# A change to a kernel

A Trainium2 kernel in Tile for eight cores. Each change is traced through the code before it is run; then its result is given, and at the end why.

## The inputs

From the reference program:

~~~python
D_MODEL = 1024
BATCH = 1
SEQ = 512
DEPTH = 2
GRID_W = 64
HEAD_DIM = 64
EPS = 1e-6
NA_HEADS = 6
NA_WIN_H = 8
NA_WIN_W = 16
A_WIDTH = NA_HEADS * HEAD_DIM
MLA_HEADS = 6
MLA_Q_RANK = 256
MLA_KV_RANK = 128
MLA_NOPE = 64
MLA_ROPE = 32
MLA_QK = MLA_NOPE + MLA_ROPE
MLA_V = 64
B_WIDTH = MLA_HEADS * MLA_V
ROPE_THETA = 10000.0
Q_BLOCK = 128
CONV_GROUPS = 4
CONV_CH = CONV_GROUPS * HEAD_DIM
CONV_W = 3
C_WIDTH = CONV_CH
D_MIX = A_WIDTH + B_WIDTH + C_WIDTH
IN_SIZES = (A_WIDTH, A_WIDTH, A_WIDTH, MLA_Q_RANK, MLA_KV_RANK, MLA_ROPE, C_WIDTH, C_WIDTH, C_WIDTH)
IN_COLS = sum(IN_SIZES)
N_EXPERTS = 16
EXPERT_FF = 1024
CAPACITY_FACTOR = 2
kernel_name = 'hybrid_natten_mla_shortconv_ec_moe'
_drawn_inputs = setup_float32
def setup_float32(seed: int = 0) -> dict:
    key = jax.random.key(0)
    ks = jax.random.split(key, 22)
    f32 = jnp.float32
    def nrm(k, shape, scale):
        return jax.random.normal(k, shape, f32) * scale
    def gain(k, shape):
        return 1.0 + 0.05 * jax.random.normal(k, shape, f32)
    res_scale = (2 * DEPTH) ** -0.5
    return {
        'x': nrm(ks[0], (BATCH, SEQ, D_MODEL), 1.0),
        'norm_mix': gain(ks[1], (DEPTH, D_MODEL)),
        'w_in': nrm(ks[2], (DEPTH, D_MODEL, IN_COLS), D_MODEL ** -0.5),
        'q_norm_a': gain(ks[3], (DEPTH, HEAD_DIM)),
        'k_norm_a': gain(ks[4], (DEPTH, HEAD_DIM)),
        'rpb': nrm(ks[5], (DEPTH, NA_HEADS, 2 * NA_WIN_H - 1, 2 * NA_WIN_W - 1), 0.1),
        'cq_norm': gain(ks[6], (DEPTH, MLA_Q_RANK)),
        'w_uq': nrm(ks[7], (DEPTH, MLA_Q_RANK, MLA_HEADS * MLA_QK), MLA_Q_RANK ** -0.5),
        'ckv_norm': gain(ks[8], (DEPTH, MLA_KV_RANK)),
        'w_ukv': nrm(ks[9], (DEPTH, MLA_KV_RANK, MLA_HEADS * (MLA_NOPE + MLA_V)), MLA_KV_RANK ** -0.5),
        'q_norm_b': gain(ks[10], (DEPTH, MLA_QK)),
        'k_norm_b': gain(ks[11], (DEPTH, MLA_QK)),
        'conv_w': nrm(ks[12], (DEPTH, CONV_W, CONV_CH), CONV_W ** -0.5),
        'out_norm': gain(ks[13], (DEPTH, D_MIX)),
        'w_out': nrm(ks[14], (DEPTH, D_MIX, D_MODEL), D_MIX ** -0.5 * res_scale),
        'norm_ffn': gain(ks[15], (DEPTH, D_MODEL)),
        'w_router': nrm(ks[16], (DEPTH, D_MODEL, N_EXPERTS), D_MODEL ** -0.5),
        'b_router': nrm(ks[17], (DEPTH, N_EXPERTS), 0.01),
        'w_gate': nrm(ks[18], (DEPTH, N_EXPERTS, D_MODEL, EXPERT_FF), D_MODEL ** -0.5),
        'w_up': nrm(ks[19], (DEPTH, N_EXPERTS, D_MODEL, EXPERT_FF), D_MODEL ** -0.5),
        'w_down': nrm(ks[20], (DEPTH, N_EXPERTS, EXPERT_FF, D_MODEL), EXPERT_FF ** -0.5),
    }
def setup_float32(seed=0):
    import zlib
    import numpy as np
    out = dict(_drawn_inputs(seed))
    spreads = {}
    factors = {'b_router': 22.387}
    for name, (base, spread) in spreads.items():
        noise = np.random.default_rng([zlib.crc32(name.encode()), seed]).standard_normal(out[name].shape)
        drawn = base * np.exp(spread * noise) if base else spread * noise
        out[name] = jnp.asarray(drawn.astype(out[name].dtype))
    for name, factor in factors.items():
        out[name] = (out[name] * factor).astype(out[name].dtype)
    return out
def setup_inputs():
    return {k: jnp.asarray(v).astype(jnp.bfloat16) for k, v in setup_float32(0).items()}
~~~

## The kernel

This version passes the check below. Parts that the changes do not touch are left out, as marked.

~~~python
import ml_dtypes
import numpy as np
import concourse.bass as bass
from concourse import mybir
F32 = mybir.dt.float32
BF = mybir.dt.bfloat16
ALU = mybir.AluOpType
AF = mybir.ActivationFunctionType
AX = mybir.AxisListType
ALL = ("core_a", "core_b", "hbm")
GROUPS = [list(range(8))]
NEG = -30000.0
EPS = 1e-6
NRING = 12
def input_shard_spec():
    s = (None, ALL, None, None)
    return {"w_gate": s, "w_up": s, "w_down": s, "conv_w": (None, None, ALL)}
def _consts():
    bfd = ml_dtypes.bfloat16
    p = np.arange(128)
    hi, lo = p // 64, p % 64
    ident = np.eye(128, dtype=np.float32)
# ... lines 23 to 32 left out
    J = (lo[:, None] == lo[None, :]).astype(np.float32)
    M0 = J * (hi[:, None] == 0)
    M1 = J * (hi[:, None] == 1)
    BO = (hi[:, None] == hi[None, :]).astype(np.float32)
    I2 = (lo[:, None] == np.arange(64)[None, :]).astype(np.float32)
    R = np.arange(8)
# ... lines 39 to 48 left out
    T = np.arange(4)[None, :] * 128 + p[:, None]
# ... lines 50 to 59 left out
def bc(ap, n):
    return ap.unsqueeze(len(ap.shape)).to_broadcast(list(ap.shape) + [n])
def kernel(tc, ins, outs):
    nc = tc.nc
    V, A, G, SP = nc.vector, nc.scalar, nc.gpsimd, nc.sync
# ... lines 65 to 72 left out
    hd = pid % 6
    cvD = [nc.dram_tensor(f"cvD{l}", [8, 32, 64], BF) for l in range(2)]
    def dap(name, off, dims):
        return bass.AP(ins[name], off, dims)
    def sync_dep(a, b):
        tc.add_manual_dep(a.ins, b.ins.name, mybir.DependencyInfo(mybir.DependencyClass.Sync, mybir.DependencyReason.DATA), reason="pace")
    with tc.sbuf_pool(name="sb", bufs=1) as sb, tc.sbuf_pool(name="wk", bufs=2) as wk, tc.sbuf_pool(name="f2p", bufs=4) as f2p, tc.sbuf_pool(name="rg", bufs=NRING) as rg, tc.psum_pool(name="pp", bufs=7) as pp, tc.psum_pool(name="pw", bufs=1) as pw:
        def ps(dt=F32):
            return pp.tile([128, 512 if dt == F32 else 1024], dt, name="ps", tag="ps")
        def f2(name):
            return f2p.tile([128, 512], F32, name=name, tag="f2")
        stream = []
        depth = [2]
        def wdma(out, in_):
            d = SP.dma_start(out=out, in_=in_)
            stream.append(d)
            if len(stream) > depth[0]:
                sync_dep(d, stream[-1 - depth[0]])
            return d
        ring = {}
# ... lines 93 to 98 left out
        def load_unit(u):
            w = rg.tile([128, 8, 512], BF, name="ring", tag="ring")
# ... lines 101 to 127 left out
            return ds
        def prefetch(n, gate=None):
            for _ in range(n):
                if nxt[0] < len(units):
                    ds = load_unit(units[nxt[0]])
                    if gate is not None:
                        for d in ds[:4]:
                            sync_dep(d, gate)
                        gate = None
                    nxt[0] += 1
        A.preload_act_table_set("natural_log_exp_and_others")
        xb = sb.tile([128, 512], BF, name="xb")
        xv = ins["x"][0].rearrange("(r n c) (h f) -> n h c r f", r=8, n=8, c=8, h=2)
        cf = sb.tile([128, cf_np.shape[1]], F32, name="cf")
        grow = sb.tile([128, 2, 2, 512], BF, name="grow")
        cbf = sb.tile([128, cbf_np.shape[1]], BF, name="cbf")
        A.dma_start(out=xb[0:64, :], in_=xv[bass.ds(pid, 1), 0].squeeze(0))
        A.dma_start(out=xb[64:128, :], in_=xv[bass.ds(pid, 1), 1].squeeze(0))
# ... lines 146 to 149 left out
        prm = sb.tile([32, 128], BF, name="prm")
        V.memset(prm[:], 0.0)
        prefetch(1)
        w16 = sb.tile([8, 2, 6, 248], BF, name="w16", tag="bigB")
        for l in range(2):
            SP.dma_start(out=w16[:, l], in_=dap("rpb", l * 2790, [[31, 8], [465, 6], [1, 248]]))
        oneh = sb.tile([8, 56], BF, name="oneh")
        SP.dma_start(out=oneh[:], in_=oneh_d[:, :])
        prefetch(1, gd)
        prc = sb.tile([6, 128], BF, name="prc")
        pq = sb.tile([128, 6], F32, name="pq")
        G.dma_start(out=prc[0:4, :], in_=ins["cq_norm"][:, :].rearrange("l (h p) -> (l h) p", p=128))
        G.dma_start(out=prc[4:6, :], in_=ins["ckv_norm"][:, :])
        wuq_b = sb.tile([128, 2, 2, 96], BF, name="wuq_b")
        for l in range(2):
            G.dma_start(out=wuq_b[:, l], in_=ins["w_uq"][l].rearrange("(k p) c -> p k c", p=128)[:, :, bass.ds(hd * 96, 96)])
        wukv = sb.tile([128, 2, 128], BF, name="wukv")
# ... lines 167 to 170 left out
        ropg = sb.tile([128, 2, 2, 32], BF, name="ropg")
        mask = sb.tile([128, 4, 256], BF, name="mask", tag="mask")
        prg = sb.tile([12, 128], BF, name="prg")
        def mid_params(gate):
            d = A.dma_start(out=prm[14:20, 0:32], in_=ins["conv_w"][:, :, :].rearrange("l t c -> (l t) c"))
            sync_dep(d, gate)
            A.dma_start(out=prm[20:24, :], in_=dap("out_norm", 768, [[1024, 2], [128, 2], [1, 128]]))
            d = SP.dma_start(out=rot[:, 0:256].rearrange("p (b c) -> p b c", b=4), in_=rot_d[:, :, :])
            sync_dep(d, gate)
            for i, nm in enumerate(("q_norm_b", "k_norm_b")):
                SP.dma_start(out=ropg[:, i], in_=dap(nm, 64, [[0, 128], [96, 2], [1, 32]]))
            SP.dma_start(out=mask[:], in_=mask_d[:, :, :])
        brow = sb.tile([128, 2, 16], BF, name="brow")
        wr = sb.tile([128, 2, 8, 16], BF, name="wr")
        idxrow = f2("idxrow")
        def late_params(gate):
            d = SP.dma_start(out=cf[:, 136:], in_=cf_d[:, 136:])
            sync_dep(d, gate)
            for l in range(2):
                for z in range(2):
                    SP.dma_start(out=prg[6 * l:6 * l + 6, z * 64:z * 64 + 64], in_=dap("out_norm", l * 1024 + z * 384, [[64, 6], [1, 64]]))
            SP.dma_start(out=brow[:], in_=dap("b_router", 0, [[0, 128], [16, 2], [1, 16]]))
            for l in range(2):
                SP.dma_start(out=wr[:, l], in_=ins["w_router"][l].rearrange("(k p) e -> p k e", p=128))
            for h in range(2):
                SP.dma_start(out=grow[h * 64:(h + 1) * 64, 1], in_=dap("norm_ffn", h * 512, [[0, 64], [1024, 2], [1, 512]]))
            SP.dma_start(out=idxrow[:], in_=idxrow_d[:, :])
        J = cf[:, 0:128]
        neps, sqn, e1, e64, e96, e256, e384, ec1 = (cf[:, 128 + i:129 + i] for i in range(8))
        identf = cf[:, 136:264]
        BO = cf[:, 264:392]
        M = [cf[:, 392:520], cf[:, 520:648]]
# ... lines 203 to 209 left out
        x = sb.tile([128, 512], F32, name="x")
        def allgather(out_ap, in_ap, pat, key="repeat"):
            with tc.collective(replica_groups=GROUPS, shared_outs=[out_ap], sems=1) as cc:
                inc = cc.remote_dma_broadcast_einops(out_ap, in_ap, remote_sem=cc.sems[0], **{key: pat})
                cc.wait_inc(cc.sems[0], inc if isinstance(inc, int) else 16, acquire=[out_ap])
        def rsq(out, in_, bias, scale=1.0):
            A.activation(out, in_, AF.Ln, bias=bias, scale=scale)
            return A.activation(out, out, AF.Exp, scale=-0.5)
        wps = pw.tile([128, 512], F32, name="warm")
# ... lines 219 to 221 left out
        class PE:
            @staticmethod
            def matmul(*a, **k):
                lastpe[0] = nc.tensor.matmul(*a, **k)
                return lastpe[0]
            @staticmethod
            def transpose(*a, **k):
                lastpe[0] = nc.tensor.transpose(*a, **k)
                return lastpe[0]
        T = PE
        def warm(n, after=None):
            with tc.issue_after(lastpe[0].ins):
                for i in range(n):
                    w = nc.tensor.matmul(wps[:], lhsT=ident, rhs=grow[:, 0].rearrange("p l f -> p (l f)")[:, 0:512], start=True, stop=True)
                    if after is not None and i == 0:
                        sync_dep(w, after)
            lastpe[0] = w
        def norm(gi, l, x):
            junk = wk.tile([128, 512], BF, name="junk", tag="junk")
            ss = wk.tile([128, 2], F32, name="ss", tag="ss")
            p = ps()
            np_ = 2 if (gi == 0 and l) else 1
            for h in range(np_):
                o = slice(h * 512 // np_, (h + 1) * 512 // np_)
                A.activation(junk[:, o], x[:, o], AF.Square, scale=1.0 / 32.0, accum_out=ss[:, h:h + 1])
                T.matmul(p[:, 0:1], lhsT=J, rhs=ss[:, h:h + 1], start=(h == 0), stop=(h == np_ - 1))
            if gi or l:
                warm(5)
            r = wk.tile([128, 1], F32, name="r", tag="r")
            rsq(r[:], p[:, 0:1], e1)
            hn = sb.tile([128, 512], BF, name="hn", tag="hn")
            V.scalar_tensor_tensor(out=hn[:], in0=x[:], scalar=r[:], in1=grow[:, gi, l, :], op0=ALU.mult, op1=ALU.mult)
            pt = ps(BF)
            for c in range(4):
                T.transpose(pt[:, c * 128:(c + 1) * 128], hn[:, c * 128:(c + 1) * 128], ident)
            hT = sb.tile([128, 4, 128], BF, name="hT", tag="hT")
            hTop[0] = V.tensor_copy(hT[:].rearrange("p c t -> p (c t)"), pt[:, 0:512])
            warm(2)
            return hn, hT
        def softmax(S, n, lsum, j):
            nm = wk.tile([128, 1], F32, name="nm", tag="nm")
            V.tensor_reduce(out=nm[:], in_=S[:, 0:n], axis=AX.X, op=ALU.max, negate=True)
            P = wk.tile([128, 512], BF, name="P", tag="P", bufs=3)
            lastexp[0] = A.activation(P[:, 0:n], S[:, 0:n], AF.Exp, bias=nm[:], accum_out=lsum[:, j:j + 1])
            return P
        X = sb.tile([128, 256], BF, name="Xc")
        V.memset(X[64:128, 0:128], 0.0)
        kTa = sb.tile([64, 640], BF, name="kTa")
        V.memset(kTa[:, 0:64], 0.0)
        V.memset(kTa[:, 576:640], 0.0)
        vx = sb.tile([128, 4, 64], BF, name="vx")
        V.memset(vx[0:64, 3], 0.0)
        V.memset(vx[64:128, 0], 0.0)
        up = sb.tile([32, 528], BF, name="up")
        V.memset(up[:, 0:1], 0.0)
        V.memset(up[:, 527:528], 0.0)
        pc = sb.tile([128, 32], F32, name="pc")
        pg = sb.tile([128, 12], F32, name="pg")
        gka = sb.tile([64, 2], F32, name="gka")
        gkb = sb.tile([96, 2], F32, name="gkb")
        gcv = sb.tile([128, 4], F32, name="gcv")
        dgw = sb.tile([32, 6, 32], BF, name="dgw")
        bob = sb.tile([128, 128], BF, name="bob")
        oneb = sb.tile([128, 128], BF, name="oneb")
        nind = sb.tile([128, 2], BF, name="nind")
        rope = sb.tile([128, 2, 2, 4, 64], F32, name="rope")
        wuq = sb.tile([128, 2, 2, 128], BF, name="wuq")
        w16t = sb.tile([8, 2, 47, 8], BF, name="w16t")
        V.memset(w16t[:], 0.0)
        biasM = sb.tile([128, 2, 4, 256], BF, name="biasM")
        tau = sb.tile([128, 8, 512], BF, name="tau")
        def derive_a():
            pt = ps(BF)
            T.transpose(pt[:, 0:6], prc[:], ident[0:6, 0:6])
            V.tensor_copy(pq[:], pt[:, 0:6])
            for l in range(2):
                for k in range(2):
                    A.activation(wuq[:, l, k, 0:96], wuq_b[:, l, k, :], AF.Copy, scale=pq[:, 2 * l + k:2 * l + k + 1])
                A.activation(wukv[:, l], wukv[:, l], AF.Copy, scale=pq[:, 4 + l:5 + l])
            wq4 = wuq[:].rearrange("p l k c -> p (l k) c")
            V.tensor_copy(wq4[:, :, 96:112], wq4[:, :, 80:96])
            V.tensor_copy(wq4[:, :, 112:128], wq4[:, :, 64:80])
        def derive_b():
            pt = ps(BF)
            T.transpose(pt[:, 0:32], prm[:], ident[0:32, 0:32])
            V.tensor_copy(pc[:], pt[:, 0:32])
            V.tensor_tensor(out=gka[:], in0=pc[0:64, 6:8], in1=pc[0:64, 8:10], op=ALU.mult)
            V.tensor_scalar(out=gka[:], in0=gka[:], scalar1=8.0, scalar2=None, op0=ALU.mult)
            V.memset(gkb[:], 96.0 ** 0.5)
            V.tensor_tensor(out=gkb[0:64, :], in0=pc[0:64, 10:12], in1=pc[0:64, 12:14], op=ALU.mult)
            V.tensor_scalar(out=gkb[0:64, :], in0=gkb[0:64, :], scalar1=96.0 ** 0.5, scalar2=None, op0=ALU.mult)
            V.tensor_scalar(out=gcv[:], in0=pc[:, 20:24], scalar1=16.0, scalar2=None, op0=ALU.mult)
            for t in range(3):
                G.tensor_tensor(out=dgw[:, t], in0=ident[0:32, 0:32], in1=pc[0:32, 14 + t:15 + t].to_broadcast([32, 32]), op=ALU.mult)
        def derive_rope(E, l):
            rv = rot[:, 0:256].rearrange("p (b c) -> p b c", b=4)
            if True:
                for i in range(2):
                    for o0, o1, i0, i1 in ((0, 32, 0, 32), (32, 48, 16, 32), (48, 64, 0, 16)):
                        E.tensor_tensor(out=rope[:, i, l, :, o0:o1], in0=rv[:, :, o0:o1], in1=ropg[:, i, l, i0:i1].unsqueeze(1).to_broadcast([128, 4, i1 - i0]), op=ALU.mult)
        def derive_c():
            pt = ps(BF)
            T.transpose(pt[:, 0:12], prg[:], ident[0:12, 0:12])
            V.tensor_scalar(out=pg[:], in0=pt[:, 0:12], scalar1=384.0 ** 0.5, scalar2=None, op0=ALU.mult)
            V.tensor_copy(bob[:], BO)
            V.memset(oneb[:], 1.0)
            for e in range(2):
                V.tensor_scalar(out=nind[:, e:e + 1], in0=M[e][:, 0:1], scalar1=0.0, scalar2=None, op0=ALU.mult)
                V.memset(nind[e * 64:e * 64 + 64, e:e + 1], -1.0)
        def derive_d():
            for t in range(3, 6):
                G.tensor_tensor(out=dgw[:, t], in0=ident[0:32, 0:32], in1=pc[0:32, 14 + t:15 + t].to_broadcast([32, 32]), op=ALU.mult)
        def derive_bias(l):
            V.tensor_copy(w16t[:, l, 8:39], w16[:, l, bass.ds(hd, 1), :].squeeze(1).rearrange("p (k o) -> p o k", k=8))
            pb = ps()
            for i in range(4):
                for g in range(4):
                    c = 4 * g + i
                    T.matmul(pb[32 * g:32 * g + 32, 0:256], lhsT=oneh[:, 24 - 8 * i:56 - 8 * i], rhs=w16t[:, l, 15 - c:47 - c, :].rearrange("p o k -> p (o k)"), start=(i == 0), stop=(i == 3), tile_position=(0, 32 * g))
            return pb
        def derive_mask(l, pb):
            V.tensor_tensor(out=biasM[:, l], in0=mask[:], in1=pb[:, 0:256].unsqueeze(1).to_broadcast([128, 4, 256]), op=ALU.add)
        def derive_tau():
            for R in range(8):
                V.tensor_scalar(out=tau[:, R, :], in0=idxrow[:], scalar1=idxcol[:, R:R + 1], scalar2=-1e-36, op0=ALU.is_lt, op1=ALU.mult)
        for l in range(2):
            wl, wn = ring["lat", l], ring["na", l]
            hn, hT = norm(0, l, Xp if l else xb)
            with tc.issue_after(hTop[0].ins):
                V.tensor_copy(x[:], Xp[:] if l else xb[:])
            agT = sb.tile([128, 8, 4, 128], BF, name="agT", tag="bigA")
            allgather(agT[:].rearrange("p r c t -> p r (c t)"), hT[:].rearrange("p c t -> p (c t)"), "R p f -> S p R f")
            def hk(k):
                return hT[:, k % 4, (k // 4) * 64:(k // 4) * 64 + 64]
            def ak(R, k):
                return agT[:, R, k % 4, (k // 4) * 64:(k // 4) * 64 + 64]
            if l == 0:
                mid_params(hTop[0])
            P3 = ps()
            for k in range(8):
                T.matmul(P3[0:64, 0:256], lhsT=hk(k), rhs=wl[:, k, 0:256], start=(k == 0), stop=(k == 7))
                T.matmul(P3[64:128, 128:288], lhsT=hk(k), rhs=wl[:, k, 256:416], start=(k == 0), stop=(k == 7))
            if l:
                warm(5)
            else:
                pb0 = derive_bias(0)
            st = wk.tile([128, 1], F32, name="st", tag="st")
            junk = wk.tile([128, 512], BF, name="junk", tag="junk")
            A.activation(junk[0:64, 0:256], P3[0:64, 0:256], AF.Square, accum_out=st[0:64, :])
            A.activation(junk[64:128, 0:128], P3[64:128, 128:256], AF.Square, accum_out=st[64:128, :])
            V.tensor_copy(X[64:128, 0:32], P3[64:128, 256:288])
            rc_ = wk.tile([128, 1], F32, name="rc_", tag="rc_")
            rco = rsq(rc_[:], st[:], neps)
            V.tensor_scalar(out=X[0:64, :], in0=P3[0:64, 0:256], scalar1=rc_[0:64, :], scalar2=sqn[0:64, :], op0=ALU.mult, op1=ALU.mult)
            V.tensor_scalar(out=X[64:128, 128:256], in0=P3[64:128, 128:256], scalar1=rc_[64:128, :], scalar2=sqn[64:128, :], op0=ALU.mult, op1=ALU.mult)
            pt = ps(BF)
            for c in range(2):
                T.transpose(pt[:, c * 128:(c + 1) * 128], X[:, c * 128:(c + 1) * 128], ident)
            cT = sb.tile([128, 256], BF, name="cT", tag="cT")
            V.tensor_copy(cT[:], pt[:, 0:256])
            if l:
                warm(8)
            else:
                derive_rope(V, 0)
                with tc.issue_after(rco.ins):
                    derive_a()
            agL = sb.tile([128, 8, 2, 128], BF, name="agL", tag="agL")
            allgather(agL[:].rearrange("p r c t -> p r (c t)"), cT[:], "R p f -> S p R f")
            PA, PV = ps(), ps()
            for b in range(4):
                for k in range(8):
                    for g in range(2):
                        m = T.matmul(PA[g * 64:g * 64 + 64, b * 128:b * 128 + 128], lhsT=ak(2 * b + g, k), rhs=wn[:, k, 0:128], start=(k == 0), stop=(k == 7))
                        if b == 2 and k == g == 0:
                            gate = m
            for b in range(4):
                for k in range(8):
                    for g in range(2):
                        T.matmul(PV[g * 64:g * 64 + 64, b * 128:b * 128 + 64], lhsT=ak(2 * b + g, k), rhs=wn[:, k, 128:192], start=(k == 0), stop=(k == 7))
            if l == 0:
                late_params(gate)
            prefetch(6 if l else 5, gate)
            sqa = f2("sqa")
            A.activation(sqa[:], PA[:], AF.Square)
            ssa = wk.tile([128, 8], F32, name="ssa", tag="ssa")
            V.tensor_reduce(out=ssa[:], in_=sqa[:].rearrange("p (j c) -> p j c", j=8), axis=AX.X, op=ALU.add)
            ra_ = wk.tile([128, 8], F32, name="ra_", tag="ra_")
            rsq(ra_[:], ssa[:], e64)
            ah = sb.tile([128, 8, 64], BF, name="ah", tag="ah")
            aho = V.tensor_tensor(out=ah[:], in0=PA[:].rearrange("p (j c) -> p j c", j=8), in1=bc(ra_[:], 64), op=ALU.mult)
            PQ, PK = ps(), ps()
            for b in range(4):
# ... lines 414 to 425 left out
            qTa = sb.tile([64, 512], BF, name="qTa", tag="qTa")
            A.activation(kTa[:, 64:576], pta[0:64, 512:1024], AF.Copy, scale=gka[:, l:l + 1])
            V.tensor_copy(qTa[:], pta[0:64, 0:512])
            if l == 0:
                with tc.issue_after(aho.ins):
                    derive_mask(0, pb0)
            SA = [ps(), ps()]
# ... lines 433 to 436 left out
            PC = ps()
# ... lines 438 to 440 left out
            vN = sb.tile([128, 4, 2, 64], BF, name="vN", tag="vN")
            qk = sb.tile([128, 2, 4, 96], BF, name="qk", tag="qk")
            rp = f2("rp")
            rpv = rp[:].rearrange("p (i b c) -> p i b c", i=2, b=4)
            ssb = wk.tile([128, 8], F32, name="ssb", tag="ssb")
# ... lines 446 to 456 left out
            rb = wk.tile([128, 8], F32, name="rb", tag="rb")
# ... lines 458 to 472 left out
            qTb = sb.tile([96, 512], BF, name="qTb", tag="qTb")
            kTb = sb.tile([96, 512], BF, name="kTb", tag="kTb")
# ... lines 475 to 480 left out
            lsum = wk.tile([128, 8], F32, name="lsum", tag="lsum")
            O = ps()
            SM = [None] * 4
            def smla(b):
                SM[b] = ps()
                T.matmul(SM[b][:, :], lhsT=qTb[:, b * 128:b * 128 + 128], rhs=kTb[:], start=True, stop=True)
            smla(0)
            smla(1)
            nma = wk.tile([128, 4], F32, name="nma", tag="nma")
# ... lines 490 to 498 left out
            for b in range(4):
                P = wk.tile([128, 256], BF, name="Pa", tag="Pa", bufs=4)
# ... lines 501 to 508 left out
            for h in range(2):
                PT = wk.tile([128, 2, 2, 128], BF, name="PTa", tag="PTa")
# ... lines 511 to 515 left out
            for b in range(4):
                PT = PTs[b // 2]
                T.matmul(O[:, b * 128:b * 128 + 64], lhsT=PT[:, b % 2, 0, :], rhs=vN[:, b, 0, :], start=True, stop=False)
                T.matmul(O[:, b * 128:b * 128 + 64], lhsT=PT[:, b % 2, 1, :], rhs=vx[:, b, :], start=False, stop=True)
            def tp(b):
                if b % 2 == 0:
                    ptm[0] = ps(BF)
                z = b % 2 * 512
                for c in range(4):
                    T.transpose(ptm[0][:, z + c * 128:z + (c + 1) * 128], Ps[b][:, c * 128:(c + 1) * 128], ident)
                PT = wk.tile([128, 4, 128], BF, name="PT", tag="PT")
                if b % 2:
                    A.copy(PT[:].rearrange("p c t -> p (c t)"), ptm[0][:, z:z + 512])
                else:
                    V.tensor_copy(PT[:].rearrange("p c t -> p (c t)"), ptm[0][:, z:z + 512])
                return PT
            def om(b, PT):
                for c in range(4):
                    T.matmul(O[:, b * 128 + 64:b * 128 + 128], lhsT=PT[:, c, :], rhs=vN[:, c, 1, :], start=(c == 0), stop=(c == 3))
# ... lines 535 to 538 left out
            PY = ps()
            for t in range(3):
                T.matmul(PY[32:64, :], lhsT=dgw[:, 3 * l + t, :], rhs=up[:, 8 * t:8 * t + 512], start=(t == 0), stop=(t == 2), tile_position=(0, 32))
            om(0, Pm[0])
            Ps.append(softmax(SM[3], 512, lsum, 7))
            om(1, Pm[1])
            yb = sb.tile([32, 512], BF, name="yb", tag="yb")
            ybo = V.tensor_tensor(out=yb[:], in0=PY[32:64, :], in1=ccs[32:64, :], op=ALU.mult)
            allgather(cvD[l][:, :, :], yb[:].rearrange("p (s f) -> p s f", s=8), "R p S f -> S R p f", key="rearrange")
            yv = sb.tile([128, 2, 64], BF, name="yv", tag="yv")
            G.dma_start(out=yv[:], in_=cvD[l][:, :, :].rearrange("(h j) p f -> (j p) h f", h=2))
            for b in (2, 3):
                om(b, tp(b))
            if l == 0:
                with tc.issue_after(ybo.ins):
                    derive_c()
            linv = wk.tile([128, 8], F32, name="linv", tag="linv")
            V.reciprocal(out=linv[:], in_=lsum[:])
            o = sb.tile([128, 4, 128], BF, name="o", tag="o")
            V.tensor_tensor(out=o[:].rearrange("p b (i c) -> p (b i) c", i=2), in0=O[:].rearrange("p (j c) -> p j c", j=8), in1=bc(linv[:], 64), op=ALU.mult)
            pt = ps(BF)
            for b in range(4):
                T.transpose(pt[:, b * 128:b * 128 + 128], o[:, b, :], ident)
            oT = sb.tile([128, 8, 64], BF, name="oT", tag="oT")
            V.tensor_copy(oT[:].rearrange("p s t -> p (s t)"), pt[:, 0:512])
            wo = [ring["out", l, dh] for dh in range(2)]
            Y = ps()
            T.matmul(Y[:, :], lhsT=identf, rhs=x[:], start=True, stop=False, skip_group_check=True)
            def outp(lt, kk, stop):
                for dh in range(2):
                    T.matmul(Y[dh * 64:dh * 64 + 64, :], lhsT=lt, rhs=wo[dh][:, kk, :], start=False, stop=stop, skip_group_check=True)
            ysq = wk.tile([128, 2, 64], BF, name="ysq", tag="ysq")
            A.activation(ysq[:], yv[:], AF.Square)
            pcv = ps()
            for h in range(2):
                T.matmul(pcv[:, 0:64], lhsT=oneb[:], rhs=ysq[:, h, :], start=(h == 0), stop=(h == 1))
            rcv = wk.tile([128, 64], F32, name="rcv", tag="rcv")
            rsq(rcv[:], pcv[:, 0:64], e256)
            yT = sb.tile([128, 2, 64], BF, name="yT", tag="yT")
            for h in range(2):
                V.scalar_tensor_tensor(out=yT[:, h, :], in0=yv[:, h, :], scalar=gcv[:, 2 * l + h:2 * l + h + 1], in1=rcv[:], op0=ALU.mult, op1=ALU.mult)
            rcO = sb.tile([128, 8, 64], BF, name="rcO", tag="rcO")
            allgather(rcO[:], oT[:], "R p S f -> S p R f", key="rearrange")
            sqo = wk.tile([128, 512], BF, name="junk", tag="junk")
            sqov = sqo[:, 0:384].rearrange("p (r t) -> p r t", r=6)
            gate = A.activation(sqov, rcO[:, 0:6, :], AF.Square)
            po = ps()
            for R in range(6):
                T.matmul(po[:, 0:64], lhsT=bob[:], rhs=sqov[:, R, :], start=(R == 0), stop=(R == 5))
            for h in range(2):
                outp(yT[:, h, :], 6 + h, False)
            ro = wk.tile([128, 64], F32, name="ro", tag="ro")
            rsq(ro[:], po[:, 0:64], e384)
            mO = sb.tile([128, 6, 64], BF, name="mO", tag="mO")
            og = f2("og")
            ogv = og[:, 0:384].rearrange("p (r t) -> p r t", r=6)
            V.tensor_tensor(out=ogv, in0=rcO[:, 0:6, :], in1=bc(pg[:, 6 * l:6 * l + 6], 64), op=ALU.mult)
            mop = V.tensor_tensor(out=mO[:], in0=ogv, in1=ro[:].unsqueeze(1).to_broadcast([128, 6, 64]), op=ALU.mult)
            prefetch(4, gate)
            for R in range(6):
                outp(mO[:, R, :], R, R == 5)
            warm(5)
            if l == 0:
                with tc.issue_after(mop.ins):
                    derive_tau()
                    derive_d()
            hn, hT = norm(1, l, Y)
            with tc.issue_after(hTop[0].ins):
                V.tensor_copy(x[:], Y[:])
            L = ps()
            for d in range(2):
                for k in range(8):
                    T.matmul(L[d * 64:d * 64 + 64, 0:16], lhsT=hk(k), rhs=wr[:, l, k, :], start=(k == 0), stop=(k == 7))
            warm(10)
            lg = wk.tile([128, 16], F32, name="lg", tag="lg")
            V.tensor_tensor(out=lg[:], in0=L[:, 0:16], in1=brow[:, l, :], op=ALU.add)
            nm = wk.tile([128, 1], F32, name="nm", tag="nm")
            V.tensor_reduce(out=nm[:], in_=lg[:], axis=AX.X, op=ALU.max, negate=True)
            ex = wk.tile([128, 8, 2], F32, name="ex", tag="ex")
            es = wk.tile([128, 1], F32, name="es", tag="es")
            A.activation(ex[:].rearrange("p s e -> p (s e)"), lg[:], AF.Exp, bias=nm[:], accum_out=es[:])
            rs = wk.tile([128, 1], F32, name="rs", tag="rs")
            V.reciprocal(out=rs[:], in_=es[:])
            affp = sb.tile([128, 8], F32, name="affp", tag="affp")
            for e in range(2):
                V.tensor_scalar(out=affp[e * 64:e * 64 + 64, :], in0=ex[e * 64:e * 64 + 64, :, e], scalar1=rs[e * 64:e * 64 + 64, :], scalar2=None, op0=ALU.mult)
            acol = sb.tile([128, 8], F32, name="acol", tag="acol")
            agH = sb.tile([128, 8, 512], BF, name="agH", tag="bigB")
            with tc.collective(replica_groups=GROUPS, shared_outs=[acol[:], agH[:]], sems=2) as cc:
                i0 = cc.remote_dma_broadcast_einops(acol[:], affp[:], remote_sem=cc.sems[0], rearrange="R p S -> S p R")
                i1 = cc.remote_dma_broadcast_einops(agH[:], hn[:], remote_sem=cc.sems[1], repeat="R p f -> S p R f")
                cc.wait_inc(cc.sems[0], i0, acquire=[acol[:]])
                cc.wait_inc(cc.sems[1], i1, acquire=[agH[:]])
            dgf = f2("dg")
            dg = dgf[:].rearrange("p (r t) -> p r t", r=8)
# ... lines 634 to 637 left out
            rk = sb.tile([128, 2, 8], F32, name="rk", tag="rk")
            G.tensor_copy(rk[:, :, 4:8], acol[:].rearrange("p (h r) -> p h r", h=2))
            D = ps()
            T.matmul(D[:, 0:32], lhsT=onesf, rhs=kc, start=True, stop=False, skip_group_check=True)
            Ds = sb.tile([128, 2, 2, 8], F32, name="Ds", tag="Ds")
            Sm = sb.tile([128, 8, 2, 64], BF, name="Sm", tag="Sm")
            def onehot(r0, r1):
                h = r0 // 4
                V.tensor_tensor(out=Sm[:, r0:r1], in0=iota.unsqueeze(1).unsqueeze(1).to_broadcast([128, r1 - r0, 2, 64]), in1=bc(Ds[:, h, :, r0 % 4:(r1 - 1) % 4 + 1].rearrange("p e r -> p r e"), 64), op=ALU.is_equal)
            def colsums(R, S0, S1):
                for S in range(S0, S1):
                    for d in range(2):
                        T.matmul(D[d * 64:d * 64 + 64, 0:32].rearrange("p (h e r) -> p h e r", h=2, e=2)[:, S // 4, :, S % 4], lhsT=cmp[:, (S - R) * 64:(S - R) * 64 + 64], rhs=nind[:], start=False, stop=False, skip_group_check=True)
            for R in range(8):
                n = 512 - 64 * R
                cmp = wk.tile([128, 512], BF, name="P", tag="P", bufs=3)
                rkop = V.scalar_tensor_tensor(out=cmp[:, 0:n], in0=A2[:, 64 * R:512], scalar=acol[:, R:R + 1], in1=tau[:, R, 64 * R:512], op0=ALU.subtract, op1=ALU.is_gt, accum_out=rk[:, R // 4, R % 4:R % 4 + 1])
                if R == 1:
                    gate = rkop
                if R < 4:
                    colsums(R, R + 1, 4)
                if R % 4 == 3:
                    h = R // 4
                    for e in range(2):
                        T.matmul(D[:, h * 16 + e * 8:h * 16 + e * 8 + 8], lhsT=M[e], rhs=rk[:, h, :], start=False, stop=True, skip_group_check=True)
                    (V.tensor_copy if h else A.copy)(Ds[:, h].rearrange("p e r -> p (e r)"), D[:, h * 16:h * 16 + 16])
                    if h:
                        onehot(4, 8)
                    else:
                        sd = sb.tile([128, 3, 2, 64], BF, name="sd", tag="sd")
                        for i in range(3):
                            for e in range(2):
                                A.activation(sd[:, i, e, :], iota, AF.Abs, scale=-1.0, bias=Ds[:, 0, e, i:i + 1])
                        A.activation(Sm[:, 0:3], sd[:], AF.Relu, scale=-1.0, bias=ec1)
                colsums(R, max(R + 1, 4), 8)
                if R == 5:
                    onehot(3, 4)
                if R in (0, 2):
                    warm(3, rkop)
            warm(3)
            depth[0] = 3
            prefetch(3 if l else 6, gate)
            depth[0] = 2
            abf = sb.tile([128, 8, 2], BF, name="abf", tag="abf")
            G.tensor_copy(abf[:].rearrange("p (h r) e -> p h e r", h=2), Ds[:, :, :, 4:8])
            xsT = sb.tile([128, 8, 128], BF, name="xsT", tag="xsT")
            Gp = [ps(), ps()]
            for c in range(4):
                for R in range(8):
                    for dh in range(2):
                        if True:
                            T.matmul(Gp[dh][:, c * 128:c * 128 + 128], lhsT=agH[dh * 64:dh * 64 + 64, R, c * 128:c * 128 + 128], rhs=Sm[dh * 64:dh * 64 + 64, R].rearrange("p e s -> p (e s)"), start=(R == 0), stop=(R == 7), skip_group_check=True)
            for c in range(2):
                A.copy(xsT[:, 2 * c:2 * c + 2, :].rearrange("p c t -> p (c t)"), Gp[0][:, 256 * c:256 * c + 256])
                V.tensor_copy(xsT[:, 4 + 2 * c:6 + 2 * c, :].rearrange("p c t -> p (c t)"), Gp[1][:, 256 * c:256 * c + 256])
            Hgu = {}
            for nm_ in ("w_gate", "w_up"):
                for q in range(2):
                    H = Hgu[nm_, q] = ps()
                    for i, k in enumerate((0, 1, 4, 5, 2, 3, 6, 7)):
                        for e in range(2):
                            T.matmul(H[e * 64:e * 64 + 64, :], lhsT=xsT[:, k, e * 64:e * 64 + 64], rhs=ring[nm_, l, e, q][:, k, :], start=(i == 0), stop=(i == 7))
            hg = [wk.tile([128, 512], BF, name="hg", tag="PT") for q in range(2)]
            for q in range(2):
                sg, vv = f2("sg"), f2("vv")
                A.activation(sg[:], Hgu["w_gate", q][:], AF.Exp, scale=-1.0)
                A.activation(sg[:], sg[:], AF.Ln, bias=ec1)
                A.activation(sg[:], sg[:], AF.Exp, scale=-1.0)
                V.tensor_tensor(out=vv[:], in0=sg[:], in1=Hgu["w_gate", q][:], op=ALU.mult)
                V.tensor_tensor(out=hg[q][:], in0=vv[:], in1=Hgu["w_up", q][:], op=ALU.mult)
            hTe = [sb.tile([128, 4, 128], BF, name="hTe", tag=t) for t in ("o", "oT")]
            Yp = [ps(), ps()]
            pth = ps(BF)
            def hidT(q):
                for c in range(4):
                    T.transpose(pth[:, q * 512 + c * 128:q * 512 + c * 128 + 128], hg[q][:, c * 128:c * 128 + 128], ident)
                for z, cp in enumerate((A.copy, V.tensor_copy)):
                    cp(hTe[q][:, 2 * z:2 * z + 2, :].rearrange("p c t -> p (c t)"), pth[:, q * 512 + z * 256:q * 512 + z * 256 + 256])
            def down(a, f0, f1):
                for f in range(f0, f1):
                    for e in range(2):
                        T.matmul(Yp[a][e * 64:e * 64 + 64, :], lhsT=hTe[f // 4][:, f % 4, e * 64:e * 64 + 64], rhs=ring["w_down", l, e, a][:, f, :], start=(f == 0), stop=(f == 7))
            hidT(0)
            pt = ps(BF)
            for R in range(8):
                T.transpose(pt[:, R * 64:R * 64 + 64], Sm[0:64, R].rearrange("p e s -> p (e s)"), ident[0:64, 0:64])
            STm = sb.tile([128, 8, 64], BF, name="STm", tag="STm")
            A.copy(STm[:].rearrange("p r t -> p (r t)"), pt[:, 0:512])
            gp = ps()
            for R in range(8):
                T.matmul(gp[:, 0:2], lhsT=Sm[0:64, R].rearrange("p e s -> p (e s)"), rhs=abf[0:64, R, :], start=(R == 0), stop=(R == 7))
            gc = sb.tile([128, 1], F32, name="gc", tag="gc")
            for e in range(2):
                V.tensor_scalar(out=gc[e * 64:e * 64 + 64, :], in0=gp[e * 64:e * 64 + 64, e:e + 1], scalar1=1.0, scalar2=None, op0=ALU.mult)
            down(0, 0, 4)
            hidT(1)
            down(0, 4, 8)
            ysg = sb.tile([128, 2, 512], BF, name="ysg", tag="ysg")
            cs = sb.tile([128, 2, 8, 256], BF, name="cs", tag="bigA")
            rc = sb.tile([128, 2, 8, 256], BF, name="rc", tag="bigB")
            def combine(a):
                for S2 in range(4):
                    C = ps()
                    for S in (2 * S2, 2 * S2 + 1):
                        for dh in range(2):
                            T.matmul(C[dh * 64:dh * 64 + 64, S % 2 * 256:S % 2 * 256 + 256], lhsT=STm[:, S, :], rhs=ysg[:, a, dh * 256:dh * 256 + 256], start=True, stop=True)
                    dst = cs[:, a, 2 * S2:2 * S2 + 2, :].rearrange("p s f -> p (s f)")
                    last = (V.tensor_copy if S2 % 2 else A.copy)(dst, C[:, :])
                allgather(rc[:, a], cs[:, a], "R p S f -> S p R f", key="rearrange")
                return last
            A.activation(ysg[:, 0], Yp[0][:, :], AF.Copy, scale=gc[:])
            down(1, 0, 4)
            if l == 0:
                derive_mask(1, derive_bias(1))
            combine(0)
            down(1, 4, 8)
            V.tensor_scalar(out=ysg[:, 1], in0=Yp[1][:, :], scalar1=gc[:], scalar2=None, op0=ALU.mult)
            last = combine(1)
            Xp = ps()
            T.matmul(Xp[:, :], lhsT=identf, rhs=x[:], start=True, stop=False, skip_group_check=True)
            warm(4, last)
            for a in range(2):
                o = slice(a * 256, a * 256 + 256)
                for R in range(8):
                    m = T.matmul(Xp[:, o], lhsT=ident, rhs=rc[:, a, R, :], start=False, stop=(R == 7), skip_group_check=True)
                if l:
                    (V.tensor_copy if a else A.copy)(xb[:, o], Xp[:, o])
            if l == 0:
                prefetch(2, m)
            warm(3)
        fin = sb.tile([64, 8, 2, 512], BF, name="fin", tag="bigA")
        with tc.collective(replica_groups=GROUPS, shared_outs=[fin[:]], sems=2) as cc:
            inc = [0, 0]
            for a in range(2):
                for h in range(2):
                    inc[a] += cc.remote_dma_broadcast_einops(fin[:, :, h, a * 256:a * 256 + 256], xb[h * 64:h * 64 + 64, a * 256:a * 256 + 256], remote_sem=cc.sems[a], repeat="R p f -> S p R f")
            for a in range(2):
                cc.wait_inc(cc.sems[a], inc[a], acquire=[fin[:, :, :, a * 256:a * 256 + 256]])
        ov = outs[0][0].rearrange("(r n c) f -> n c r f", r=8, n=8, c=8)
        for n in range(8):
            (SP, A, G)[n % 3].dma_start(out=ov[n], in_=fin[:, n].rearrange("p h f -> p (h f)"))
~~~

## The check

Each version is built for the chip and then run in the instruction-level simulator with its race detector on. The run must end, and the outputs must be finite and agree with the reference within bounds. A version can fail by a data race, a semaphore race, a deadlock, NaN or inf, wrong values, a read of memory that it has not written, or a refusal by the build. The simulator fills memory that was never written with NaN and refuses most reads of bytes that still belong to an earlier tile. Tile gives a tile its slot at its first write; tiles of one tag take their slots in the order in which the code first writes them, while other ready work may be reordered; a deadlock over slots is found when the kernel is built.

## Change 1, to the kernel above

~~~diff
--- before.py
+++ after.py
@@ -246,7 +246,7 @@
                 A.activation(junk[:, o], x[:, o], AF.Square, scale=1.0 / 32.0, accum_out=ss[:, h:h + 1])
                 T.matmul(p[:, 0:1], lhsT=J, rhs=ss[:, h:h + 1], start=(h == 0), stop=(h == np_ - 1))
             if gi or l:
-                warm(5)
+                warm(4)
             r = wk.tile([128, 1], F32, name="r", tag="r")
             rsq(r[:], p[:, 0:1], e1)
             hn = sb.tile([128, 512], BF, name="hn", tag="hn")
@@ -400,7 +400,7 @@
                         T.matmul(PV[g * 64:g * 64 + 64, b * 128:b * 128 + 64], lhsT=ak(2 * b + g, k), rhs=wn[:, k, 128:192], start=(k == 0), stop=(k == 7))
             if l == 0:
                 late_params(gate)
-            prefetch(6 if l else 5, gate)
+            prefetch(5 if l else 4, gate)
             sqa = f2("sqa")
             A.activation(sqa[:], PA[:], AF.Square)
             ssa = wk.tile([128, 8], F32, name="ssa", tag="ssa")
@@ -560,10 +560,12 @@
             for b in range(4):
                 T.transpose(pt[:, b * 128:b * 128 + 128], o[:, b, :], ident)
             oT = sb.tile([128, 8, 64], BF, name="oT", tag="oT")
-            V.tensor_copy(oT[:].rearrange("p s t -> p (s t)"), pt[:, 0:512])
+            gate = V.tensor_copy(oT[:].rearrange("p s t -> p (s t)"), pt[:, 0:512])
+            prefetch(5, gate)
             wo = [ring["out", l, dh] for dh in range(2)]
             Y = ps()
             T.matmul(Y[:, :], lhsT=identf, rhs=x[:], start=True, stop=False, skip_group_check=True)
+            warm(5)
             def outp(lt, kk, stop):
                 for dh in range(2):
                     T.matmul(Y[dh * 64:dh * 64 + 64, :], lhsT=lt, rhs=wo[dh][:, kk, :], start=False, stop=stop, skip_group_check=True)
@@ -581,12 +583,13 @@
             allgather(rcO[:], oT[:], "R p S f -> S p R f", key="rearrange")
             sqo = wk.tile([128, 512], BF, name="junk", tag="junk")
             sqov = sqo[:, 0:384].rearrange("p (r t) -> p r t", r=6)
-            gate = A.activation(sqov, rcO[:, 0:6, :], AF.Square)
+            A.activation(sqov, rcO[:, 0:6, :], AF.Square)
             po = ps()
             for R in range(6):
                 T.matmul(po[:, 0:64], lhsT=bob[:], rhs=sqov[:, R, :], start=(R == 0), stop=(R == 5))
             for h in range(2):
                 outp(yT[:, h, :], 6 + h, False)
+            warm(3)
             ro = wk.tile([128, 64], F32, name="ro", tag="ro")
             rsq(ro[:], po[:, 0:64], e384)
             mO = sb.tile([128, 6, 64], BF, name="mO", tag="mO")
@@ -594,10 +597,9 @@
             ogv = og[:, 0:384].rearrange("p (r t) -> p r t", r=6)
             V.tensor_tensor(out=ogv, in0=rcO[:, 0:6, :], in1=bc(pg[:, 6 * l:6 * l + 6], 64), op=ALU.mult)
             mop = V.tensor_tensor(out=mO[:], in0=ogv, in1=ro[:].unsqueeze(1).to_broadcast([128, 6, 64]), op=ALU.mult)
-            prefetch(4, gate)
             for R in range(6):
                 outp(mO[:, R, :], R, R == 5)
-            warm(5)
+            warm(2)
             if l == 0:
                 with tc.issue_after(mop.ins):
                     derive_tau()
@@ -664,16 +666,16 @@
                     if h:
                         onehot(4, 8)
                     else:
-                        sd = sb.tile([128, 3, 2, 64], BF, name="sd", tag="sd")
-                        for i in range(3):
+                        sd = sb.tile([128, 2, 2, 64], BF, name="sd", tag="sd")
+                        for i in range(2):
                             for e in range(2):
                                 A.activation(sd[:, i, e, :], iota, AF.Abs, scale=-1.0, bias=Ds[:, 0, e, i:i + 1])
-                        A.activation(Sm[:, 0:3], sd[:], AF.Relu, scale=-1.0, bias=ec1)
+                        A.activation(Sm[:, 0:2], sd[:], AF.Relu, scale=-1.0, bias=ec1)
                 colsums(R, max(R + 1, 4), 8)
                 if R == 5:
-                    onehot(3, 4)
-                if R in (0, 2):
-                    warm(3, rkop)
+                    onehot(2, 4)
+                if R in (0, 1, 4, 6):
+                    warm(2, rkop)
             warm(3)
             depth[0] = 3
             prefetch(3 if l else 6, gate)
@@ -691,20 +693,30 @@
                 A.copy(xsT[:, 2 * c:2 * c + 2, :].rearrange("p c t -> p (c t)"), Gp[0][:, 256 * c:256 * c + 256])
                 V.tensor_copy(xsT[:, 4 + 2 * c:6 + 2 * c, :].rearrange("p c t -> p (c t)"), Gp[1][:, 256 * c:256 * c + 256])
             Hgu = {}
-            for nm_ in ("w_gate", "w_up"):
-                for q in range(2):
-                    H = Hgu[nm_, q] = ps()
-                    for i, k in enumerate((0, 1, 4, 5, 2, 3, 6, 7)):
-                        for e in range(2):
-                            T.matmul(H[e * 64:e * 64 + 64, :], lhsT=xsT[:, k, e * 64:e * 64 + 64], rhs=ring[nm_, l, e, q][:, k, :], start=(i == 0), stop=(i == 7))
+            def ffn(nm_, q, i0, i1):
+                if i0 == 0:
+                    Hgu[nm_, q] = ps()
+                H = Hgu[nm_, q]
+                for i in range(i0, i1):
+                    k = (0, 1, 4, 5, 2, 3, 6, 7)[i]
+                    for e in range(2):
+                        T.matmul(H[e * 64:e * 64 + 64, :], lhsT=xsT[:, k, e * 64:e * 64 + 64], rhs=ring[nm_, l, e, q][:, k, :], start=(i == 0), stop=(i == 7))
+            for q in range(2):
+                ffn("w_gate", q, 0, 8)
+            ffn("w_up", 0, 0, 8)
+            ffn("w_up", 1, 0, 6)
             hg = [wk.tile([128, 512], BF, name="hg", tag="PT") for q in range(2)]
-            for q in range(2):
+            def silu(q):
                 sg, vv = f2("sg"), f2("vv")
                 A.activation(sg[:], Hgu["w_gate", q][:], AF.Exp, scale=-1.0)
                 A.activation(sg[:], sg[:], AF.Ln, bias=ec1)
                 A.activation(sg[:], sg[:], AF.Exp, scale=-1.0)
                 V.tensor_tensor(out=vv[:], in0=sg[:], in1=Hgu["w_gate", q][:], op=ALU.mult)
-                V.tensor_tensor(out=hg[q][:], in0=vv[:], in1=Hgu["w_up", q][:], op=ALU.mult)
+                vvs.append(vv)
+            vvs = []
+            silu(0)
+            silu(1)
+            V.tensor_tensor(out=hg[0][:], in0=vvs[0][:], in1=Hgu["w_up", 0][:], op=ALU.mult)
             hTe = [sb.tile([128, 4, 128], BF, name="hTe", tag=t) for t in ("o", "oT")]
             Yp = [ps(), ps()]
             pth = ps(BF)
@@ -718,6 +730,8 @@
                     for e in range(2):
                         T.matmul(Yp[a][e * 64:e * 64 + 64, :], lhsT=hTe[f // 4][:, f % 4, e * 64:e * 64 + 64], rhs=ring["w_down", l, e, a][:, f, :], start=(f == 0), stop=(f == 7))
             hidT(0)
+            ffn("w_up", 1, 6, 8)
+            V.tensor_tensor(out=hg[1][:], in0=vvs[1][:], in1=Hgu["w_up", 1][:], op=ALU.mult)
             pt = ps(BF)
             for R in range(8):
                 T.transpose(pt[:, R * 64:R * 64 + 64], Sm[0:64, R].rearrange("p e s -> p (e s)"), ident[0:64, 0:64])
@@ -729,8 +743,8 @@
             gc = sb.tile([128, 1], F32, name="gc", tag="gc")
             for e in range(2):
                 V.tensor_scalar(out=gc[e * 64:e * 64 + 64, :], in0=gp[e * 64:e * 64 + 64, e:e + 1], scalar1=1.0, scalar2=None, op0=ALU.mult)
+            hidT(1)
             down(0, 0, 4)
-            hidT(1)
             down(0, 4, 8)
             ysg = sb.tile([128, 2, 512], BF, name="ysg", tag="ysg")
             cs = sb.tile([128, 2, 8, 256], BF, name="cs", tag="bigA")
@@ -743,16 +757,23 @@
                             T.matmul(C[dh * 64:dh * 64 + 64, S % 2 * 256:S % 2 * 256 + 256], lhsT=STm[:, S, :], rhs=ysg[:, a, dh * 256:dh * 256 + 256], start=True, stop=True)
                     dst = cs[:, a, 2 * S2:2 * S2 + 2, :].rearrange("p s f -> p (s f)")
                     last = (V.tensor_copy if S2 % 2 else A.copy)(dst, C[:, :])
-                allgather(rc[:, a], cs[:, a], "R p S f -> S p R f", key="rearrange")
                 return last
-            A.activation(ysg[:, 0], Yp[0][:, :], AF.Copy, scale=gc[:])
+            def gated(a):
+                A.activation(ysg[:, a, 0:256], Yp[a][:, 0:256], AF.Copy, scale=gc[:])
+                V.tensor_scalar(out=ysg[:, a, 256:512], in0=Yp[a][:, 256:512], scalar1=gc[:], scalar2=None, op0=ALU.mult)
+            gated(0)
             down(1, 0, 4)
-            if l == 0:
-                derive_mask(1, derive_bias(1))
             combine(0)
             down(1, 4, 8)
-            V.tensor_scalar(out=ysg[:, 1], in0=Yp[1][:, :], scalar1=gc[:], scalar2=None, op0=ALU.mult)
+            gated(1)
             last = combine(1)
+            if l == 0:
+                with tc.issue_after(last.ins):
+                    derive_mask(1, derive_bias(1))
+            with tc.collective(replica_groups=GROUPS, shared_outs=[rc[:]], sems=2) as cc:
+                inc = [cc.remote_dma_broadcast_einops(rc[:, a], cs[:, a], remote_sem=cc.sems[a], rearrange="R p S f -> S p R f") for a in range(2)]
+                for a in range(2):
+                    cc.wait_inc(cc.sems[a], inc[a], acquire=[rc[:, a]])
             Xp = ps()
             T.matmul(Xp[:, :], lhsT=identf, rhs=x[:], start=True, stop=False, skip_group_check=True)
             warm(4, last)
~~~

### Trace

1. Hunks in order.
- `norm`: `warm(5)` becomes 4; touches bank `wps`.
- Prefetch after `late_params`: 6/5 becomes 5/4 (tag `ring`, SP).
- After the `oT` copy: new `prefetch(5, gate)`, gated on that DVE copy; `warm(5)` after the first `Y` matmul.
- `sqov` loses its gate role; `warm(3)` is added; `prefetch(4, gate)` goes; the following `warm(5)` becomes 2.
- `sd` shrinks to [128,2,2,64]; ACT makes `Sm[:,0:2]`; `onehot(2, 4)`; warms at R = 0, 1, 4, 6.
- The FFN becomes `ffn`, `silu` and `vvs`, with `w_up` q=1 split 0–6 and 6–8.
- `hidT(1)` moves ahead of `down(0,0,4)`.
- `combine` loses its allgather; `gated` splits the scaling of `ysg` over ACT and DVE; `derive_mask(1, derive_bias(1))` moves behind `combine(1)` under `issue_after(last.ins)`; one collective with two semaphores fills `rc` (tag `bigB`).

2. Ring. Are all units still loaded? Before: 2+5+4+6+2+6+4+3 = 32. After: 2+4+5+6+2+5+5+3 = 32. Running counts after: 2, 6, 11, 17, 19, 24, 29, 32. Both versions meet at 11, 17, 19, 29 and 32. `wo` is looked up after 11 and 29 units rather than 7 and 25, so its lookup only gains units. In layer 0, 11 units fit the 12 slots, so the moved loads need no slot release. In layer 1, indices 24–28 reuse the slots of 12–16. The unit order and `load_unit`'s DMAs are partly left out; two layers of 2 + 2 + 12 lookups also make 32. The gate itself, the `oT` copy, waits on nothing that these loads supply if units follow order of use.

3. Warms. Each writes `wps` with `start=True, stop=True`. That tile has its own pool, so another bank than `Y`; the `first_mm` clear described in the Trainium skill's page "PSUM — Partial Sum Buffer" stays inside one bank. `Y`'s open sum is untouched. `warm(2, rkop)` at R=6 follows `colsums(6, 7, 8)`, which already needs that `cmp`. No new cycle arises.

4. One-hot coverage. ACT writes `Sm` rows 0, 1 from `sd[:, 0:2]`. `onehot(2, 4)` has h=0 and takes `Ds[:, 0, :, 2:4]`, since (4-1)%4+1 = 4; output [128,2,2,64] matches both broadcasts. `onehot(4, 8)` takes `Ds[:,1,:,0:4]`. Rows 0–7 are each written once. `Ds[:,0]` is written at R=3, before the read at R=5.

5. The split FFN group. For q=1, i=0 starts each half: e=0 writes partitions 0–63 and e=1 writes 64–127, which are different quadrants. Trips i=0..5 run, then `hidT(0)` transposes into `pth`, another bank, then i=6, 7 with `stop` at 7. The bits of H survive. `hg[1]` is computed after that second part. `vvs = []` is executed before `silu(0)`, so the name exists.

6. PSUM slots. First writes run gate0, gate1, up0, up1, `pth`, `pt`, `gp`, then `Yp[0]`: the eighth. The readers that free gate0 and gate1 (`vv`), up0 (`hg[0]`) and up1 (`hg[1]`) all stand earlier in code than `pt`. No slot wait points forward here. The f2 tag takes sg, vv, sg, vv: four tiles on four slots, with `vvs[0]` read after `silu(1)`; that fits. `hidT(1)` before `down(0,0,4)` needs `hg[1]`, already issued. Closed.

7. `gated(a)`: ACT reads Yp columns 0–255 and DVE reads 256–511 of one bank. Two readers on one bank × quadrant collide on the chip, but Tile serialises same-bank pairs of engines within a tensor. Together they cover all 512 columns of `ysg[:, a]`. Closed.

8. The merged collective. `cs[:, 0]` and `cs[:, 1]` are complete before it. Each broadcast has its own semaphore and its own `wait_inc` with its own `inc`. The einops string is the same one, now passed as `rearrange`. Nothing is lost but overlap.

9. The moved bias. `derive_bias(1)` begins with `V.tensor_copy(w16t[:, l, 8:39], w16[:, l, ...])`. Where does `w16` live? `w16 = sb.tile([8, 2, 6, 248], BF, name="w16", tag="bigB")`, in pool `sb` with `bufs=1`. The same tag holds `agH` and then `rc`. So the one `bigB` slot goes w16 → agH(l=0) → rc(l=0) → agH(l=1) → rc(l=1). `agH` can receive the slot only when `w16` is released, and a release waits for every accessor of `w16`, the layer-1 copy included.

10. Does the code before the change have that same wait? There the copy also stands after `agH` in program order. Its inputs are only the `w16` DMA, `hd` and the memset of `w16t`; its output is a `w16t` slice. Nothing in it depends on `agH`, so the scheduler may take it early as ready work, release `w16`, and then give `agH` the slot. Program order alone does not bind it. That accounts for the passing version.

11. What binds it now? `with tc.issue_after(last.ins): derive_mask(1, derive_bias(1))`. `last` is returned by `combine(1)` for S2=3: `V.tensor_copy if S2 % 2 else A.copy` gives `V.tensor_copy`, a DVE instruction. The block's edges go on instructions of that engine, and the `w16t` copy is a DVE instruction. So the copy must now be ordered after `last`.

12. Follow `last` back. It reads `C`, from `ysg[:, 1]`, from `Yp[1]`, from `hTe`, from `hg`, from `xsT`, from `Gp`, whose matmuls have `lhsT=agH[...]`. It therefore needs layer 0's `agH` written by the collective. The cycle is: `agH` slot ← release of `w16` ← copy in `derive_bias(1)` ← `last` ← `agH`. Every edge is in printed lines.

13. Could another fact break the cycle? The edge is NoSync, yet it still orders the scheduling, and on one DVE queue the copy would stand behind `last`, which cannot run. A second slot does not exist with `bufs=1`. `if l == 0` is true on the first trip, so the block is traced. `derive_bias(0)` reads only `w16[:, 0]`, but release is per tile, not per slice. The block's matmuls on PE get no edge, but they wait for the copy. `derive_mask`'s `mask` has its own tag and is not involved.

14. Weighing. Steps 2 to 8 leave no fault. The cycle of steps 9 to 13 does not depend on timing: the deliberate delay of the bias work pins the last reader of `w16` behind data that needs `w16`'s slot. The scheduler should run out of ready work at layer 0's `agH`, and the forecast is a deadlock over the `bigB` slot, found when the kernel is built.

Verdict before the run: it deadlocks (chance of passing: 4 in 100).

### Result

The version deadlocked.

~~~text
concourse.bass_interp.DeadlockException: Deadlock detected!
Tile agH_883 (needed by I-884, InstRemoteDMABroadcastHostgenTriggerAnt from kernel.py::629) is waiting for a slot of tag 'bigB' of pool 'sb' (bufs=1); all of that tag's slots are held by w16_135.
If the tiles on a line above must be live at the same time, raise bufs= for their tag or give some of them another tag.
Core 0, ins I-886, InstRemoteDMABroadcastHostgenTriggerAnt from kernel.py::630 deadlocked waiting for instruction I-884, InstRemoteDMABroadcastHostgenTriggerAnt from kernel.py::629 to complete in instruction I-886
Core 0, ins I-887, InstRemoteDMABroadcastHostgenTriggerAnt from kernel.py::631 deadlocked waiting for instruction I-884, InstRemoteDMABroadcastHostgenTriggerAnt from kernel.py::629 to complete in instruction I-887
Core 0, ins I-887, InstRemoteDMABroadcastHostgenTriggerAnt from kernel.py::631 deadlocked waiting for instruction I-886, InstRemoteDMABroadcastHostgenTriggerAnt from kernel.py::630 to start in instruction I-887
Core 0, ins I-888, InstRemoteWaitInc from kernel.py::632 deadlocked waiting for instruction I-886, InstRemoteDMABroadcastHostgenTriggerAnt from kernel.py::630 to complete in instruction I-888
Core 0, ins I-888, InstRemoteWaitInc from kernel.py::632 deadlocked waiting for instruction I-884, InstRemoteDMABroadcastHostgenTriggerAnt from kernel.py::629 to start in instruction I-888
Core 0, ins I-888, InstRemoteWaitInc from kernel.py::632 deadlocked waiting for instruction I-887, InstRemoteDMABroadcastHostgenTriggerAnt from kernel.py::631 to start in instruction I-888
Core 0, ins I-889, InstRemoteWaitInc from kernel.py::633 deadlocked waiting for instruction I-887, InstRemoteDMABroadcastHostgenTriggerAnt from kernel.py::631 to complete in instruction I-889
Core 0, ins I-889, InstRemoteWaitInc from kernel.py::633 deadlocked waiting for instruction I-884, InstRemoteDMABroadcastHostgenTriggerAnt from kernel.py::629 to start in instruction I-889
[cut]
~~~

## Trying a fix

Steps 9 to 13 found this: `agH_883` waits for the one `bigB` slot, held by `w16_135`, whose layer-1 copy `tc.issue_after(last.ins)` pins behind `last`. The repair can make that copy independent of `last`; copying both layers in `derive_bias(0)` keeps the delayed bias work.

~~~diff
--- before.py
+++ after.py
@@ -333,5 +333,7 @@
                 G.tensor_tensor(out=dgw[:, t], in0=ident[0:32, 0:32], in1=pc[0:32, 14 + t:15 + t].to_broadcast([32, 32]), op=ALU.mult)
         def derive_bias(l):
-            V.tensor_copy(w16t[:, l, 8:39], w16[:, l, bass.ds(hd, 1), :].squeeze(1).rearrange("p (k o) -> p o k", k=8))
+            if l == 0:
+                for j in range(2):
+                    V.tensor_copy(w16t[:, j, 8:39], w16[:, j, bass.ds(hd, 1), :].squeeze(1).rearrange("p (k o) -> p o k", k=8))
             pb = ps()
             for i in range(4):
~~~

Both reads of `w16` now stand before layer 0's `agH`, so the `bigB` slot can be released. `w16t` keeps its own storage and holds layer 1's slice until the late matmuls; no tile or slot is added. In the delayed block only the `biasM` addition on DVE follows `last`. The PSUM order C, `pb`, `Xp` has its readers in code order. A second fault in the change's other hunks, which never ran, remains the main risk. Chance of passing: 88 in 100.

The patched version passed the check.

The run confirms that with both reads of `w16` ahead of layer 0's `agH` the kernel builds and passes, the change's other hunks included, though none was tested alone; the patched version was not run on a chip. The patch cures the fault. It gives up only the delay of layer 1's `w16t` copy. By the code, placing that copy beside `derive_rope(V, 0)`, also ahead of `agH` and outside the delayed block, should serve too.

## Why change 1 failed

Tile hands the one slot of a `bufs=1` tag on only when every accessor of the tile that holds it has been ordered, and an `issue_after` edge counts in that order although it is NoSync. So no accessor of the holder, reader or writer, may be ordered behind anything that needs the tag's next tile.

Before the change the same copy also stood after `agH` in the code, but its inputs tied it to nothing of `agH`, so it could be ordered early.

On a chip. The build stops while the instructions are being ordered, so no program exists and nothing reaches a chip.

The trace in hindsight. The forecast was right, and by the true cause. Steps 9 to 13 decided it, and they hold.

Step 8's "now passed as `rearrange`" marks no change: `allgather` already passed that string under the same keyword, through `key="rearrange"`. The ring counts of step 2 recount to 32 in both versions.

Step 2 rested in part on the left-out lines of `load_unit` and the unit order, and on a conditional about order of use; the pass of the patched version, which keeps those prefetches, supports it. That pass likewise supports steps 3 to 8 in the simulator. Step 10's early ordering of the copy in the first kernel fits that kernel's pass, though no printed schedule shows it.

To carry over. When an instruction is moved under `tc.issue_after`, list the tiles it reads or writes and their tags: for each, check that the instruction it must follow does not depend on a later tile that can get its slot only when this one is released. With `bufs=1` that is the next tile of the tag.
